# A change to a kernel

A Trainium2 kernel in raw Bass. Each change is traced through the code before it is run; then its result is given, and at the end why.

## The inputs

From the reference program:

~~~python
D_MODEL = 1024
BATCH = 1
SEQ = 256
DEPTH = 2
N_A_LAYERS = DEPTH // 2
N_B_LAYERS = DEPTH - N_A_LAYERS
D_FF = 256 * ((8 * D_MODEL // 3 + 255) // 256)
CONV_WIDTH = 3
HEAD_DIM = 64
N_HEADS = D_MODEL // (2 * HEAD_DIM)
Q_BLOCK = 128
EPS = 1e-6
LAMBDA_STD = 0.1
DEPTH_2 = 1
A_HEADS = 4
A_DK = 128
A_DV = 128
A_CHUNK = 64
A_QK_W = A_HEADS * A_DK
A_V_W = A_HEADS * A_DV
B_HEADS = 8
B_KV_GROUPS = 2
B_HPG = B_HEADS // B_KV_GROUPS
B_HEAD_DIM = 64
B_Q_W = B_HEADS * B_HEAD_DIM
B_KV_W = B_KV_GROUPS * B_HEAD_DIM
CMP_LEN = 32
CMP_STRIDE = 16
CMP_HIDDEN = 256
SEL_LEN = 64
SEL_TOPK = 16
WINDOW = 512
FORCE_SCORE = 1e4
NEG = -1e30
ROPE_THETA = 500000.0
ROT_DIM = B_HEAD_DIM // 4
D_FF_2 = 4 * D_MODEL
IN_SIZES = [A_QK_W, A_QK_W, A_V_W, A_V_W,
            B_Q_W, 6 * B_KV_W, 3 * B_HEADS,
            2 * D_MODEL]
N_IN = int(sum(IN_SIZES))
SPLIT_POINTS = [int(v) for v in np.cumsum(IN_SIZES)[:-1]]
_drawn_inputs = setup_inputs
def setup_inputs(seed=0):
    out = dict(first_inputs(seed))
    for name, value in second_inputs(seed + 1).items():
        if name != "x":
            out[name + "_2"] = value
    return out
def setup_inputs(seed=0):
    import zlib
    import numpy as np
    out = dict(_drawn_inputs(seed))
    spreads = {}
    factors = {'g_kv': 3.3,
     'g_subln': 4.71,
     'norm1_g_2': 7.3,
     'lb_param_2': 4.169,
     'hgrn_norm_g_2': 8.0,
     'cmp_pe_k_2': 23.133,
     'cmp_pe_v_2': 50.597,
     'cmp_w1_k_2': 3.743,
     'cmp_w2_k_2': 3.594,
     'norm2_g_2': 16.845,
     'final_g_2': 7.725}
    for name, (base, spread) in spreads.items():
        noise = np.random.default_rng([zlib.crc32(name.encode()), seed]).standard_normal(out[name].shape)
        drawn = base * np.exp(spread * noise) if base else spread * noise
        out[name] = __import__('jax').numpy.asarray(drawn.astype(out[name].dtype))
    for name, factor in factors.items():
        out[name] = (out[name] * factor).astype(out[name].dtype)
    return out
~~~

## The kernel

This version passes the check below. Parts that the changes do not touch are left out, as marked.

~~~python
import math
from contextlib import ExitStack
import numpy as np
import concourse.bass as bass
from concourse import mybir
from concourse.alu_op_type import AluOpType as ALU
F32 = mybir.dt.float32
F32R = mybir.dt.float32r
I32 = mybir.dt.int32
ACT = mybir.ActivationFunctionType
AX = mybir.AxisListType
P = 128
# ... lines 13 to 15 left out
S = TT * P
# ... lines 17 to 24 left out
N_IN = 5400
HGRN_H = 4
CH = 64
NCMP = (S - 32) // 16 + 1
C_Q, C_F, C_V, C_G, C_BQ = 0, 512, 1024, 1536, 2048
# ... lines 30 to 39 left out
        self.slot, self.raw_before, self.split_before = slot, raw_before, split_before
# ... lines 41 to 47 left out
    def add(self, slot, kt, cols, pieces, split=True, step=0):
# ... lines 49 to 139 left out
def two_blocks(nc, a, out, stop=None):
    ctx = ExitStack()
    with ctx:
        def sb(name, shape, dt=F32):
            return ctx.enter_context(nc.sbuf_tensor(name, shape, dt))
        def sem(name):
            return ctx.enter_context(nc.semaphore(name))
        st = plan(a)
        ent, seg = st.entries, st.segment
# ... lines 149 to 162 left out
        ident = sb("ident", [P, P])
        rows1 = proj[:, 2 * N_IN - 2 * P:2 * N_IN - P]
        rows2 = proj[0:N_SM2, 2 * N_IN - P:2 * N_IN]
        warm = sb("warm", [P, 1])
# ... lines 167 to 174 left out
        GU = ctx.enter_context(nc.psum_tensor("GU", [P, 2, 512], F32))
        DD = ctx.enter_context(nc.psum_tensor("DD", [P, 4, 512], F32))
# ... lines 177 to 180 left out
        used = [sem(f"used{i}") for i in range(4)]
        gu_ready = sem("gu_ready")
        gu_used = [sem(f"gu_used{i}") for i in range(2)]
        d_ready = sem("d_ready")
        d_used = [sem(f"d_used{i}") for i in range(2)]
        t_ready = [sem(f"t_ready{i}") for i in range(2)]
        t_used = [sem(f"t_used{i}") for i in range(2)]
# ... lines 188 to 201 left out
        ssq_ready = sem("ssq_ready")
        rs_ready = sem("rs_ready")
        act_chain, dve_chain, pool_chain = sem("act_chain"), sem("dve_chain"), sem("pool_chain")
        const_ready = sem("const_ready")
# ... lines 206 to 224 left out
        def order(name, t=1):
            return SQUARES.index(("pre3" if name == "pre4" else name, t)) + 1
# ... lines 227 to 234 left out
        def P3(lo, n, base=0, width=N_IN):
            return proj[:, base:base + TT * width].rearrange("p (t n) -> p t n", t=TT)[:, :, lo:lo + n]
# ... lines 237 to 285 left out
        def turn(base, name):
            bank = 0 if name in BANK0 else 1
# ... lines 288 to 324 left out
        amask = at[:, :, :].rearrange("p a n -> p (a n)")[:, 0:1024].rearrange("p (t n) -> p t n", t=TT)
        ya = P3(C_Q, 512)
# ... lines 327 to 332 left out
        g1x = junk[:, 768:1008].rearrange("p (h g e c) -> p h g e c", h=2, g=2, e=4)
        kd = flat.rearrange("p (i t g u d) -> p i t g u d", i=4, t=TT, g=2, u=2)
        pflat = psc[:, :, :].rearrange("p b n -> p (b n)")
        csc, pc, pcT = pflat[:, 0:240], pflat[:, 240:480], pflat[0:120, 480:736]
        merged = tmp[:, :, :]
        parts = P3(C_V + 256, S)
        gate_cols = P3(C_GATE, 24)
        def qT2(j, lo_, n_):
            return P3(C_F, 512)[:, j // 2, (j % 2) * S + lo_:(j % 2) * S + lo_ + n_]
        MIX0 = ["tq0", "tk0", "tk2", "T00", "T10", "V0", "T20", "V2", "T30", "gtk", "T40", "W2", "V4", "T50", "T60", "T70", "pcT", "V6", "fa0", "fm0", "fm2"]
        MIX1 = ["tq1", "tk1", "tk3", "T01", "T11", "V1", "T21", "T31", "gtv", "V3", "T41", "VC", "T51", "T61", "V5", "T71", "V7", "fa1", "fm1", "fm3"]
        def spot(base, name):
            bank = 0 if name in MIX0 else 1
            return base[bank] + (MIX0, MIX1)[bank].index(name) + 1
        def win_at(g):
            return seg["w_in"] + 2 * g if g < 10 else seg["w_in_end"] + 2 * (g - 10)
        def win_bank(g):
            return DD if g == 10 else GU
        gate_exp, csc_used, mg_ready = sem("gate_exp"), sem("csc_used"), sem("mg_ready")
        br_ready, br_used = [sem(f"br_ready{i}") for i in range(4)], [sem(f"br_used{i}") for i in range(4)]
# ... lines 353 to 372 left out
        def _(sp):
# ... lines 374 to 450 left out
        def _(pe):
# ... lines 452 to 483 left out
            def bank_transposes(bank, blocks, rows=P):
                if n.t[bank]:
                    pe.wait_ge(t_used[bank], n.t[bank])
# ... lines 487 to 489 left out
                mm.then_inc(t_ready[bank], 1)
# ... lines 491 to 500 left out
            def x_hi(dst, e, half, t):
                ts, m = slice(t * P, (t + 1) * P), e.cols
                pe.wait_ge(hi_done[e.slot], e.split_before + 1)
# ... lines 504 to 811 left out
            def pe_attention():
# ... lines 813 to 844 left out
                def scores(h):
                    if h >= 2:
                        pe.wait_ge(ate_done, h - 1)
                    banks = score_banks(h)
                    for half in range(2):
                        for c in range(2):
                            pick, rows = causal(half, c)
                            pe.matmul(diagonal(banks[:, c, :]), pick, rows, start=(half == 0), stop=False, skip_group_check=True)
                    for c in range(2):
                        cs = slice(64 * c, 64 * c + 64)
                        for qi in range(TT):
                            mm = pe.matmul(banks[:, c, keys(qi)], qT[cs, h, qi * P:(qi + 1) * P],
                                           kT[cs, h, 0:(qi + 1) * P], start=False, stop=True, skip_group_check=True)
                    mm.then_inc(ats_ready, 1)
                def probs_t(h):
                    pe.wait_ge(a_ready, h + 1)
                    bank_transposes(0, [(j * P, psc[:, h % 2, j * P:(j + 1) * P]) for j in range(3)])
                def values(h):
                    b, hs = h % 2, slice(h * P, (h + 1) * P)
                    pe.wait_ge(t_used[0], turn(base, f"T{h}"))
                    pe.wait_ge(t_used[1], n.t[1])
                    pe.matmul(TB[:, 1, 0:P], at[:, b, 0:P], vtok[:, 0, hs], start=True, stop=True)
                    pe.matmul(TB[:, 1, P:2 * P], at[:, b, P:2 * P], vtok[:, 0, hs], start=True, stop=False)
                    pe.matmul(TB[:, 1, P:2 * P], at[:, b, 2 * P:3 * P], vtok[:, 1, hs], start=False, stop=True)\
                        .then_inc(t_ready[1], 1)
                    n.t[1] += 1
# ... lines 871 to 937 left out
                o_blocks(1, 0, (6, 7)).then_inc(d_ready, 1)
# ... lines 939 to 946 left out
            def pe_mixers():
# ... lines 948 to 975 left out
                def win(g, part):
# ... lines 977 to 993 left out
                def kv_products():
                    wait_xt()
                    for i, bank in ((0, DD[:, 2, :]), (1, DD[:, 3, :]), (2, DD[:, 0, :])):
# ... lines 997 to 999 left out
                        for h in range(HGRN_H):
                            kc = (h // 2) * 512 + (2 * (h % 2) + t) * P
                            mm = pe.matmul(bank[:, h * P:(h + 1) * P], kltok[rows, kc:kc + P],
                                           P3(C_V, 512)[rows, t, h * P:(h + 1) * P], start=True, stop=True)
                        mm.then_inc(kv_ready, 1)
                def ho_products():
                    pe.wait_ge(st_ready, 3)
                    for t in range(TT):
                        pe.wait_ge(am_ready, t + 1)
                        bank = DD[:, 3 - t, :]
                        for h in range(HGRN_H):
                            hs = slice(h * P, (h + 1) * P)
                            mm = pe.matmul(bank[:, hs], amask[:, t, hs], P3(C_V, 512)[:, t, hs], start=True, stop=False,
                                           skip_group_check=True)
                            for i in range(2 * t, 2 * t + 2):
                                if i:
                                    r0 = CH * (i % 2)
                                    mm = pe.matmul(bank[r0:r0 + CH, hs], heads4(hq)[:, h, i * CH:(i + 1) * CH],
                                                   states[:, i - 1, hs], start=False, stop=True, skip_group_check=True)
                        mm.then_inc(ho_ready, 1)
                def q_fill(b):
                    bank_transposes(b, [((2 * j + t) * P, P3(C_BQ, 512)[:, t, (2 * b + j) * P:(2 * b + j + 1) * P])
# ... lines 1022 to 1025 left out
                def scores(u):
                    _, j, g, kk, _ = unit(u)
                    if u >= 2:
                        pe.wait_ge(exp_done, u - 1)
                    pair = DD[:, 2 * (u % 2):2 * (u % 2) + 2, :]
                    for half in range(2):
                        for c in range(2):
                            pick, rows = causal(half, c)
                            pe.matmul(diagonal(pair[:, c, :]), pick, rows, start=(half == 0), stop=False, skip_group_check=True)
                    for c in range(2):
                        cs = slice(64 * c, 64 * c + 64)
                        for qi in range(TT):
                            mm = pe.matmul(pair[:, c, keys(qi)], qT2(j, qi * P, P)[cs, :], kk[cs, g, 0:(qi + 1) * P],
                                           start=False, stop=True, skip_group_check=True)
                    mm.then_inc(sc_ready, 1)
                def probs_t(u, c):
                    pe.wait_ge(norm_ready, u + 1)
                    bank_transposes(c, [(q * P, sm[:, u % 2, c, q * P:(q + 1) * P]) for q in range(3)])
                def values(u):
                    b, vals = u % 2, unit(u)[4]
                    for c in range(2):
                        pe.wait_ge(t_used[c], spot(base, f"T{u}{c}"))
                    pe.wait_ge(t_used[b], n.t[b])
                    for c in range(2):
                        pe.matmul(TB[64 * c:64 * c + 64, b, 0:S], vals[:, 0, :], at[:, b, 3 * P * c:3 * P * c + S], start=True, stop=False)
                    for c in range(2):
                        mm = pe.matmul(TB[64 * c:64 * c + 64, b, P:S], vals[:, 1, :], at[:, b, 3 * P * c + S:3 * P * (c + 1)],
                                       start=False, stop=True)
                    mm.then_inc(t_ready[b], 1)
                    n.t[b] += 1
# ... lines 1056 to 1064 left out
                def hidden_sums(i):
                    pe.wait_ge(parts_ready, i + 1)
                    pe.wait_ge(t_used[i], n.t[i])
                    for hh in range(2):
                        mm = pe.matmul(TB[:, i, 32 * hh:32 * hh + 30], parts[:, i, hh * P:(hh + 1) * P], quads[:, 0:2 * NCMP],
                                       start=True, stop=True)
                    mm.then_inc(t_ready[i], 1)
                    n.t[i] += 1
# ... lines 1073 to 1100 left out
                def branch(q, t):
# ... lines 1102 to 1136 left out
                pe.wait_ge(t_used[0], spot(base, "tq0"))
                pe.wait_ge(t_used[1], spot(base, "tq1"))
                pe.wait_ge(mask_ready, 2)
                pe.wait_ge(t_used[0], spot(base, "tk2"))
                scores(0)
                kd_fill(3)
                pe.wait_ge(ho_copied, 2)
                scores(1)
                for t in range(TT):
                    pe.wait_ge(gu_used[t], n.gu)
                win(8, "a0")
                win(8, "a1")
                probs_t(0, 0)
                scores(2)
                probs_t(0, 1)
                win(8, "b0")
                probs_t(1, 0)
                probs_t(1, 1)
                values(0)
                win(8, "b1")
                values(1)
                scores(3)
                probs_t(2, 0)
                probs_t(2, 1)
                for t in range(TT):
                    pe.wait_ge(gu_used[t], n.gu)
                compress(0, 0)
                compress(0, 1)
                pe.wait_ge(t_used[1], spot(base, "tk3"))
                scores(4)
                values(2)
                compress(1, 0)
                compress(1, 1)
                probs_t(3, 0)
                probs_t(3, 1)
                hidden_sums(0)
                scores(5)
                pe.wait_ge(parts_ready, 2)
                win(9, "a0")
                hidden_sums(1)
                values(3)
                probs_t(4, 0)
                win(9, "a1")
                scores(6)
                pe.wait_ge(t_used[0], spot(base, "gtk"))
                keys_of_blocks()
                probs_t(4, 1)
                win(9, "b0")
                win(9, "b1")
                values(4)
                pe.wait_ge(t_used[1], spot(base, "gtv"))
                values_of_blocks()
                scores(7)
                probs_t(5, 0)
                probs_t(5, 1)
                pe.wait_ge(t_used[0], spot(base, "W2"))
                for t in range(TT):
                    pe.wait_ge(gu_used[t], n.gu)
                block_scores()
                probs_t(6, 0)
                probs_t(6, 1)
                win(10, "a0")
                values(5)
                probs_t(7, 0)
                win(10, "a1")
                block_probs_t()
                probs_t(7, 1)
                pe.wait_ge(t_used[0], spot(base, "pcT"))
                pe.wait_ge(t_used[1], spot(base, "VC"))
# ... lines 1206 to 1215 left out
                pe.wait_ge(t_used[0], spot(base, "fa0"))
                pe.wait_ge(t_used[1], spot(base, "fa1"))
# ... lines 1218 to 1236 left out
                pe.wait_ge(t_used[0], spot(base, "fm0"))
                pe.wait_ge(t_used[1], spot(base, "fm1"))
# ... lines 1239 to 1244 left out
                pe.wait_ge(t_used[0], spot(base, "fm2"))
                pe.wait_ge(t_used[1], spot(base, "fm3"))
                w_out(0, 1, 0)
                w_out(0, 1, 1).then_inc(d_ready, 1)
# ... lines 1249 to 1288 left out
                first_part(1, e0, 0, 2).then_inc(used[e0.slot], 1)
                first_part(0, e1, 1, 2).then_inc(gu_ready, 1)
                first_part(1, e1, 1, 0)
                first_part(1, e1, 1, 2).then_inc(used[e1.slot], 1)
                n.next, n.gu, n.t, n.xh = 2, 1, [1, 1], 4
            def other_columns():
                pe.wait_ge(small_loaded, SMALL_LOADS * 16)
                pe.transpose(DD[:, 3, 0:P], rows1[:, :], ident[:, :])
                pe.transpose(DD[:, 3, P:P + N_SM2], rows2[:, :], ident[0:N_SM2, 0:N_SM2]).then_inc(cols_t, 1)
            pe.wait_ge(gains_loaded, 16)
            pe.wait_ge(const_ready, 1)
            pe.transpose(DD[:, 3, 0:96], rows1[0:96, :], ident[0:96, 0:96]).then_inc(cols_t, 1)
            pe.wait_ge(x_loaded[0], 16)
            first_bank(0, 0)
            first_bank(0, 1)
            ffn("ffn0")
            pe_conv()
            ffn("ffn1")
            head()
            group("d")
            group("gu")
            for t in range(TT):
                pe.wait_ge(gu_used[t], n.gu - 1)
                pe.wait_ge(d_used[t], n.d)
# ... lines 1313 to 1322 left out
        def _(act):
            n = Places()
            n.ssq = 0
            def split(e, d=0):
                if e.split:
                    s, size = e.slot, e.kt * e.cols
                    act.wait_ge(loaded[s], (d + e.raw_before + 1) * 32)
                    if e.split_before or not isinstance(d, int):
                        act.wait_ge(used[s], d + e.split_before)
                    nc.scalar.activation(whi[s][:, 0:size], raw[s][:, 0:size], ACT.Copy).then_inc(hi_done[s], 1)
            def split_to(i):
                while n.next < min(i, len(ent)):
                    split(ent[n.next])
                    n.next += 1
# ... lines 1337 to 1343 left out
            def sumsq(name, t):
                c = ncol[name] + t
                act.wait_ge(ssq_ready, n.ssq)
                n.ssq += 1
                assert n.ssq == order(name, t)
                nc.scalar.activation(junk[:, :], x[:, t, :], ACT.Square, accum_out=ssq[:, c:c + 1]).then_inc(ssq_ready, 1)
            def post_sq(i, t, last):
                if t == 0:
                    n.d += 1
                    act.wait_ge(d_ready, n.d)
                else:
                    act.wait_ge(used[last.slot], last.split_before + 1)
                c = ncol[f"post{i}"] + t
                act.wait_ge(ssq_ready, n.ssq)
                n.ssq += 1
                assert n.ssq == order(f"post{i}", t)
                nc.scalar.activation(junk[:, :], DD[:, 2 * t:2 * t + 2, :].rearrange("p a n -> p (a n)"),
                                     ACT.Square, accum_out=ssq[:, c:c + 1]).then_inc(ssq_ready, 1)
# ... lines 1362 to 1376 left out
            def after_rows(i, pre, then):
                last = ent[seg[then] - 1]
# ... lines 1379 to 1388 left out
            def evacuate(name, seg_name, groups, dst, scale=None, first=0, later=None):
                base = seg[seg_name]
                for g in range(first, groups[0]):
# ... lines 1392 to 1395 left out
                    else:
                        n.d += 1
                        act.wait_ge(d_ready, n.d)
                        src, read = DD[:, 0, :], d_used[0]
                    if g == 0:
                        act.wait_ge(rs_ready, order(name))
# ... lines 1402 to 1410 left out
            def ffn(name, pre, i=None, pre_next=None, then="end"):
# ... lines 1412 to 1426 left out
                def gate_rows(last, t):
                    if t == 0:
                        act.wait_ge(gu_ready, gu0 + 1 + last)
                    elif not last:
                        act.wait_ge(used[first1.slot], first1.split_before + 1)
                    else:
                        act.wait_ge(used[later1.slot], later1.split_before + steps - 1)
# ... lines 1434 to 1439 left out
                def inner_low_sums(p, g, d):
                    if p == 0:
                        act.wait_ge(w_ready, d + w0 + g)
                    else:
                        act.wait_ge(used[later1.slot], d + later1.split_before + g)
# ... lines 1445 to 1486 left out
                if nd == 1:
# ... lines 1488 to 1493 left out
                    last = ent[e + 1]
# ... lines 1495 to 1548 left out
            def act_attention():
# ... lines 1550 to 1554 left out
                def exps(h):
                    b, banks = h % 2, score_banks(h)
                    if h >= 2:
                        act.wait_ge(a_ready, h - 1)
                    act.wait_ge(atm_ready, h + 1)
                    for c in range(2):
                        for qi in range(TT):
                            e = nc.scalar.activation(sm[:, b, c, keys(qi)], banks[:, c, keys(qi)], ACT.Exp,
                                                     bias=nmx[:, b, c, qi:qi + 1], accum_out=den[:, b, c, qi:qi + 1])
                    e.then_inc(ate_done, 1)
                def probs(h):
                    act.wait_ge(t_ready[0], turn(base, f"T{h}"))
                    if h >= 2:
                        act.wait_ge(t_ready[1], turn(base, f"V{h - 2}"))
                    nc.scalar.activation(at[:, h % 2, 0:3 * P], TB[:, 0, 0:3 * P], ACT.Copy).then_inc(t_used[0], 1)
# ... lines 1570 to 1625 left out
            def act_mixers():
                def group(g):
                    if g in (1, 3):
                        n.d += 1
                        act.wait_ge(d_ready, n.d)
# ... lines 1631 to 1635 left out
                    if g == 0:
                        act.wait_ge(rs_ready, order("pre7"))
                    m = ent[seg["w_in"] + 2 * g].cols
                    nc.scalar.activation(P3(512 * g, m)[:, 0, :], src[:, 0:m], ACT.Copy, scale=rcol("pre7", 0)).then_inc(read, 1)
# ... lines 1640 to 1642 left out
                nc.scalar.activation(lbe, lbt, ACT.Exp).then_inc(lbe_ready, 1)
                for g in range(3):
                    group(g)
                def bank(b):
# ... lines 1647 to 1658 left out
                nc.scalar.activation(he, hf, ACT.Exp).then_inc(e_ready, 1)
                nc.scalar.activation(hx, hf, ACT.Exp, scale=-1.0).then_inc(e_ready, 1)
                act.wait_ge(bd_ready, 1)
                nc.scalar.activation(hf, hf, ACT.Exp).then_inc(el_ready, 1)
# ... lines 1663 to 1665 left out
                nc.scalar.activation(P3(C_G, 512), P3(C_G, 512), ACT.Silu).then_inc(gates_ready, 1)
# ... lines 1667 to 1673 left out
                def evac(g):
                    n.gu += 1
                    act.wait_ge(gu_ready, n.gu)
                    m = ent[win_at(g)].cols
                    nc.scalar.activation(P3(512 * g, m)[:, 0, :], win_bank(g)[:, 0, 0:m], ACT.Copy, scale=rcol("pre7", 0)).then_inc(gu_used[0], 1)
                def gate_exps():
                    for t in range(TT):
                        act.wait_ge(gu_used[t], g6)
                    nc.scalar.activation(gate_cols, gate_cols, ACT.Exp, scale=-1.0).then_inc(gate_exp, 1)
                g6 = n.gu + 1
                def q_copy():
                    act.wait_ge(t_ready[0], spot(base, "tq0"))
                    nc.scalar.activation(P3(C_F, 512)[:, 0, :], TB[:, 0, :], ACT.Copy, scale=0.125).then_inc(t_used[0], 1)
                def kc_copy():
                    act.wait_ge(t_ready[0], spot(base, "tk0"))
# ... lines 1689 to 1691 left out
                def ks_copy():
                    act.wait_ge(t_ready[0], spot(base, "tk2"))
                    nc.scalar.activation(g1_[:, 0:512], TB[:, 0, :], ACT.Copy).then_inc(t_used[0], 1)
                def exps(u):
                    b = u % 2
                    act.wait_ge(mx_ready, u + 1)
                    for c in range(2):
                        for qi in range(TT):
                            e = nc.scalar.activation(sm[:, b, c, keys(qi)], DD[:, 2 * b + c, keys(qi)], ACT.Exp,
                                                     bias=nmx[:, b, c, qi:qi + 1], accum_out=den8[:, u, c, qi:qi + 1])
                    e.then_inc(exp_done, 1)
                def probs(u, c):
                    if u >= 2:
                        act.wait_ge(t_ready[u % 2], spot(base, f"V{u - 2}"))
                    act.wait_ge(t_ready[c], spot(base, f"T{u}{c}"))
                    nc.scalar.activation(at[:, u % 2, 3 * P * c:3 * P * (c + 1)], TB[:, c, 0:3 * P], ACT.Copy).then_inc(t_used[c], 1)
                def parts_copy(i):
                    e = ent[seg["cmp"] + 2 * i + 1]
                    act.wait_ge(lo_done[e.slot], e.raw_before + 1)
                    nc.scalar.activation(parts[:, i, :], GU[:, i, 0:S], ACT.Copy).then_inc(parts_ready, 1)
                def gelu_keys():
                    act.wait_ge(t_ready[0], spot(base, "gtk"))
                    nc.scalar.activation(g1k, TB[:, 0, 0:64].rearrange("p (h n) -> p h n", h=2)[:, :, 0:30], ACT.Gelu_apprx_tanh)\
                        .then_inc(t_used[0], 1)
                def gelu_values():
                    act.wait_ge(t_ready[1], spot(base, "gtv"))
# ... lines 1718 to 1722 left out
                def kc_block_copy():
                    act.wait_ge(t_ready[0], spot(base, "W2"))
# ... lines 1725 to 1734 left out
                def branch_done(q):
                    for e in ent[seg["branch"] + q:seg["branch"] + q + 2]:
                        act.wait_ge(used[e.slot], e.split_before + 1)
# ... lines 1738 to 1740 left out
                def high(name, k0, scale):
                    b = (k0 // 2) % 2
                    act.wait_ge(t_ready[b], spot(base, name))
# ... lines 1744 to 1756 left out
                evac(7)
                act.wait_ge(ho_ready, 1)
                nc.scalar.activation(ya[:, 0, :], DD[:, 3, :], ACT.Copy).then_inc(ho_copied, 1)
                split_to(win_at(9) + 1)
                ks_copy()
                split_to(win_at(9) + 1 + 1)
                exps(0)
                exps(1)
                probs(0, 0)
                probs(0, 1)
                exps(2)
                probs(1, 0)
                probs(1, 1)
                evac(8)
                probs(2, 0)
                probs(2, 1)
                exps(3)
                parts_copy(0)
                probs(3, 0)
                probs(3, 1)
                parts_copy(1)
                exps(4)
                gelu_keys()
                gelu_values()
                split_to(win_at(10) + 1)
                probs(4, 0)
                exps(5)
                split_to(win_at(10) + 1 + 1)
                kc_block_copy()
                split_to(seg["branch"] + 0 + 1)
                probs(4, 1)
                evac(9)
                exps(6)
                probs(5, 0)
                probs(5, 1)
                exps(7)
                probs(6, 0)
                probs(6, 1)
                act.wait_ge(cmx_ready, 1)
                nc.scalar.activation(csc, csc, ACT.Exp).then_inc(cexp_ready, 1)
                probs(7, 0)
                act.wait_ge(t_ready[0], spot(base, "pcT"))
                nc.scalar.activation(pcT, TB[0:120, 0, 0:S], ACT.Copy).then_inc(t_used[0], 1)
                probs(7, 1)
                split_to(seg["branch"] + 1 + 1)
                act.wait_ge(used[ga.slot], ga.split_before + 1)
                high("fa0", 0, col2[:, R_HG:R_HG + 1])
                high("fa1", 2, col2[:, R_HG:R_HG + 1])
                evac(10)
                split_to(seg["branch"] + 2 + 1)
                act.wait_ge(used[gb.slot], gb.split_before + 1)
# ... lines 1808 to 1810 left out
                split_to(seg["branch"] + 3 + 1)
# ... lines 1812 to 1824 left out
            act.wait_ge(const_ready, 1)
# ... lines 1826 to 1875 left out
        def _(dve):
# ... lines 1877 to 1882 left out
            def split(e, d=0):
                if e.split:
                    s, size = e.slot, e.kt * e.cols
                    dve.wait_ge(hi_done[s], d + e.split_before + 1)
                    nc.vector.tensor_tensor(wlo[s][:, 0:size], raw[s][:, 0:size], whi[s][:, 0:size].bitcast(F32),
                                            ALU.subtract).then_inc(lo_done[s], 1)
            def split_to(i):
                while n.next < min(i, len(ent)):
                    split(ent[n.next])
                    n.next += 1
            def prep_bank(cols, t, b):
                n.t[b] += 1
                n.xh += 1
                dve.wait_ge(xh_done, n.xh)
                ts = slice(t * P, (t + 1) * P)
                for kk in range(4):
                    k = 4 * b + kk
                    ins = nc.vector.scalar_tensor_tensor(
                        out=xl[:, k, ts], in0=TB[:, b, kk * P:(kk + 1) * P], scalar=cols(k),
                        in1=xh[:, k, ts].bitcast(F32), op0=ALU.mult, op1=ALU.subtract)
                ins.then_inc(t_used[b], 1)
            def post_tmp(i, t):
                if t == 0:
                    n.d += 1
                    dve.wait_ge(gain_loaded[i % 2], 16 * (i // 2 + 1))
                dve.wait_ge(ssq_ready, order(f"post{i}", t))
                for nn in range(2):
                    cs = slice(512 * nn, 512 * nn + 512)
                    ins = nc.vector.scalar_tensor_tensor(out=tmp[:, t, cs], in0=DD[:, 2 * t + nn, :], scalar=HALF[i],
                                                         in1=gain[:, i % 2, cs], op0=ALU.mult, op1=ALU.mult)
                ins.then_inc(d_used[t], 1)
            def post_x(i, t, nn):
                if nn == 0:
                    dve.wait_ge(rs_ready, order(f"post{i}", t))
                    dve.wait_ge(d_used[t], n.d)
                cs = slice(512 * nn, 512 * nn + 512)
                nc.vector.scalar_tensor_tensor(out=x[:, t, cs], in0=tmp[:, t, cs], scalar=rcol(f"post{i}", t),
                                               in1=x[:, t, cs], op0=ALU.mult, op1=ALU.add).then_inc(x_ready, 1)
            def enter(pre, then, i=None):
                if i is not None:
                    post_tmp(i, 1)
                    post_x(i, 1, 0)
                    post_x(i, 1, 1)
                if pre != "pre0":
                    split_to(seg[then] + 3)
                for b in range(2):
                    prep_bank(PRE[pre], 1, b)
                split_to(seg[then] + (3 if then[:2] == "ff" else 4))
            def after_rows(i, pre, then):
                split_to(seg[then] + 1)
                post_tmp(i, 0)
                post_x(i, 0, 0)
                post_x(i, 0, 1)
                split_to(seg[then] + 2)
                for b in range(2):
                    prep_bank(PRE[pre], 0, b)
                enter(pre, then, i)
            def add_rows(t, last):
                if t == 0:
                    n.d += 1
                    dve.wait_ge(d_ready, n.d)
                else:
                    dve.wait_ge(used[last.slot], last.split_before + 1)
# ... lines 1946 to 1948 left out
            def evacuate(name, seg_name, groups, dst, scale=None, after=None, first=0, later=None):
                base = seg[seg_name]
                dve.wait_ge(rs_ready, order(name))
                if scale is not None:
                    dve.wait_ge(r8_ready, 1)
                for g in range(first, groups[0]):
                    e = ent[base + 2 * g + 1]
                    dve.wait_ge(used[e.slot], e.split_before + 1)
# ... lines 1957 to 1974 left out
            def ffn(name, pre, i=None, pre_next=None, then="end"):
# ... lines 1976 to 1985 left out
                def hidden_rows(last, t):
                    if nd == 1:
                        dve.wait_ge(sg_done[t], sg0 + 1 + last)
# ... lines 1989 to 1991 left out
                    else:
                        dve.wait_ge(gu_used[t], gu0 + 1 + last)
# ... lines 1994 to 2026 left out
                dve.wait_ge(rs_ready, order(pre, 0) if pre == "pre0" else order(pre))
# ... lines 2028 to 2068 left out
            def dve_setup():
                dve.wait_ge(cols_ready, 2)
                nc.vector.tensor_scalar(gsub, col2[:, R_SUB:R_SUB + 1], 1.0 - LAMBDA_INIT, None, ALU.mult).then_inc(gsub_ready, 1)
                dve.wait_ge(const_ready, 1)
# ... lines 2073 to 2123 left out
            def dve_attention():
# ... lines 2125 to 2129 left out
                def maxima(h):
                    b, banks = h % 2, score_banks(h)
                    if h >= 2:
                        dve.wait_ge(ate_done, h - 1)
                    dve.wait_ge(ats_ready, h + 1)
                    for qi in range(TT):
                        ins = nc.vector.tensor_reduce(nmx[:, b, :, qi], banks[:, :, keys(qi)], AX.X, ALU.max, negate=True)
                    ins.then_inc(atm_ready, 1)
# ... lines 2138 to 2230 left out
            def dve_mixers():
# ... lines 2232 to 2294 left out
                def evac(g):
                    e = ent[win_at(g) + 1]
                    dve.wait_ge(used[e.slot], e.split_before + 1)
                    n.gu += 1
                    nc.vector.tensor_scalar(P3(512 * g, e.cols)[:, 1, :], win_bank(g)[:, 1, 0:e.cols], rcol("pre7", 1),
                                            None, ALU.mult).then_inc(gu_used[1], 1)
                def chunk_states():
                    banks = [DD[:, 2, :], DD[:, 3, :], DD[:, 0, :]]
                    for i in range(3):
# ... lines 2304 to 2306 left out
                        else:
                            dve.wait_ge(st_ready, i)
                            for h in range(HGRN_H):
                                hs = slice(h * P, (h + 1) * P)
# ... lines 2311 to 2322 left out
                def q_copy():
                    dve.wait_ge(t_ready[1], spot(base, "tq1"))
                    nc.vector.tensor_scalar(P3(C_F, 512)[:, 1, :], TB[:, 1, :], 0.125, None, ALU.mult).then_inc(t_used[1], 1)
                def vc_copy():
                    dve.wait_ge(t_ready[1], spot(base, "tk1"))
# ... lines 2328 to 2330 left out
                def kw_copy():
                    dve.wait_ge(t_ready[1], spot(base, "tk3"))
# ... lines 2333 to 2343 left out
                def blocks(i):
                    c2, f_, r0 = ((kc2, ff_k, R_PEK), (vc2, ff_v, R_PEV))[i]
                    dve.wait_ge(t_used[i], spot(base, ("tk0", "tk1")[i]))
                    dve.wait_ge(hss_ready, 1)
                    by = c2.rearrange("p g (c s) -> p s g c", s=16)
                    for half in range(2):
                        ins = nc.vector.tensor_tensor(
                            f_[:, 8 * half:8 * half + 8, :, :], by[:, 0:16:2, :, half:half + 15],
                            col2[:, r0 + 8 * half:r0 + 8 * half + 8].unsqueeze(2).unsqueeze(3).broadcast_to([P, 8, 2, 15]), ALU.add)
                    ins.then_inc(ffk_ready, 1)
# ... lines 2354 to 2357 left out
                def maxima(u):
                    b = u % 2
                    dve.wait_ge(sc_ready, u + 1)
                    for qi in range(TT):
                        ins = nc.vector.tensor_reduce(nmx[:, b, :, qi], DD[:, 2 * b:2 * b + 2, keys(qi)], AX.X, ALU.max, negate=True)
                    ins.then_inc(mx_ready, 1)
                def normalise(u):
                    br, j, g, _, _ = unit(u)
                    b = u % 2
                    dve.wait_ge(exp_done, u + 1)
                    chain(nc.vector.reciprocal(rdn8[:, u, :, :], den8[:, u, :, :]))
                    gv = gate_cols[:, :, 3 * 2 * j + br + 1:3 * (2 * j + 2):3].rearrange("p t i -> p i t")
                    chain(nc.vector.tensor_tensor(wgt8[:, u, :, :], rdn8[:, u, :, :], gv, ALU.mult))
                    p4 = sm[:, b, :, :].rearrange("p c (k n) -> p c k n", n=P)
                    for q, ks in ((0, slice(0, 1)), (1, slice(1, 3))):
                        ins = nc.vector.tensor_tensor(p4[:, :, ks, :], p4[:, :, ks, :],
                                                      wgt8[:, u, :, q:q + 1].unsqueeze(3).broadcast_to([P, 2, q + 1, P]), ALU.mult)
                    ins.then_inc(norm_ready, 1)
                def outputs(u):
                    br, j, b = unit(u)[0], unit(u)[1], u % 2
                    dve.wait_ge(t_ready[b], spot(base, f"V{u}"))
                    if br == 0:
                        nc.vector.tensor_copy(yT[:, j, :], TB[:, b, 0:S]).then_inc(t_used[b], 1)
                    else:
                        dve.wait_ge(t_used[b], spot(base, f"V{j}"))
                        nc.vector.tensor_tensor(yT[:, j, :], yT[:, j, :], TB[:, b, 0:S], ALU.add).then_inc(t_used[b], 1)
                def block_values_diag():
                    dve.wait_ge(t_ready[1], spot(base, "VC"))
# ... lines 2386 to 2410 left out
                def block_outputs(b):
                    dve.wait_ge(oc_ready, 1)
                    for u in range(2):
                        dve.wait_ge(t_used[u], spot(base, f"V{4 + 2 * b + u}"))
                    y2 = yT[:, 2 * b:2 * b + 2, :].rearrange("p k n -> p (k n)")
                    nc.vector.tensor_tensor(y2, y2, GU[:, b, :], ALU.add).then_inc(yb_ready, 1)
# ... lines 2417 to 2421 left out
                def merge_a(nn, t):
# ... lines 2423 to 2426 left out
                    else:
                        dve.wait_ge(used[e.slot], e.split_before + 1)
                    src = (GU if nn == 0 else DD)[:, t, :]
                    nc.vector.tensor_tensor(merged[:, t, cs], src, P3(C_MG + 512 * nn, 512)[:, t, :], ALU.mult).then_inc(br_used[nn], 1)
                def merge_b(nn, t):
# ... lines 2432 to 2435 left out
                    else:
                        dve.wait_ge(used[e.slot], e.split_before + 1)
# ... lines 2438 to 2460 left out
                split_to(win_at(8) + 1 + 1)
# ... lines 2462 to 2466 left out
                split_to(win_at(9) + 1)
                evac(7)
                maxima(0)
                head_squares()
                maxima(1)
                normalise(0)
                kw_copy()
                normalise(1)
                maxima(2)
                blocks(0)
                normalise(2)
                outputs(0)
                split_to(win_at(9) + 1 + 1)
                evac(8)
                outputs(1)
                maxima(3)
                blocks(1)
                head_norms()
                maxima(4)
                normalise(3)
                outputs(2)
                dve.wait_ge(gates_ready, 1)
                nc.vector.tensor_tensor(ya, ya, P3(C_G, 512), ALU.mult).then_inc(ya_ready, 1)
                normalise(4)
                outputs(3)
                maxima(5)
                split_to(win_at(10) + 1)
                split_to(win_at(10) + 1 + 1)
                normalise(5)
                maxima(6)
                split_to(seg["branch"] + 0 + 1)
                evac(9)
                outputs(4)
                block_values_diag()
                maxima(7)
                normalise(6)
                block_softmax_1()
                block_softmax_2()
                normalise(7)
                block_softmax_3()
                outputs(5)
                block_outputs(0)
                outputs(6)
                outputs(7)
                block_outputs(1)
                low("fa0", 0, col2[:, R_HG:R_HG + 1])
                low("fa1", 2, col2[:, R_HG:R_HG + 1])
                evac(10)
                split_to(seg["branch"] + 1 + 1)
                low_sums(0)
                split_to(seg["branch"] + 2 + 1)
                low_sums(1)
                merge_a(0, 0)
                split_to(seg["branch"] + 3 + 1)
# ... lines 2521 to 2629 left out
        def _(pool):
            count = [0]
            def chain(ins):
                count[0] += 1
                ins.then_inc(pool_chain, 1)
                pool.wait_ge(pool_chain, count[0])
# ... lines 2636 to 2638 left out
            def norms(first, last):
                for i in range(order(first, 0) - 1, order(last)):
                    c = ncol[SQUARES[i][0]] + SQUARES[i][1]
                    pool.wait_ge(ssq_ready, i + 1)
                    norm(1, ssq[:, c:c + 1], msq[:, c:c + 1], rs[:, c:c + 1], D, rs_ready)
            done = [0]
            def row_columns(name):
                pool.wait_ge(rs_ready, order(name))
# ... lines 2647 to 2739 left out
~~~

## The check

Each version is built for the chip and then run in the instruction-level simulator with its race detector on. The run must end, and the outputs must be finite and agree with the reference within bounds. A version can fail by a data race, a semaphore race, a deadlock, NaN or inf, wrong values, a read of memory that it has not written, or a refusal by the build. The simulator fills memory that was never written with NaN and refuses most reads of bytes that still belong to an earlier tile.

## Change 1, to the kernel above

~~~diff
--- before.py
+++ after.py
@@ -1901,11 +1901,14 @@
                         out=xl[:, k, ts], in0=TB[:, b, kk * P:(kk + 1) * P], scalar=cols(k),
                         in1=xh[:, k, ts].bitcast(F32), op0=ALU.mult, op1=ALU.subtract)
                 ins.then_inc(t_used[b], 1)
-            def post_tmp(i, t):
+            def post_tmp(i, t, last=None):
                 if t == 0:
                     n.d += 1
                     dve.wait_ge(gain_loaded[i % 2], 16 * (i // 2 + 1))
-                dve.wait_ge(ssq_ready, order(f"post{i}", t))
+                if t == 0:
+                    dve.wait_ge(d_ready, n.d)
+                else:
+                    dve.wait_ge(used[last.slot], last.split_before + 1)
                 for nn in range(2):
                     cs = slice(512 * nn, 512 * nn + 512)
                     ins = nc.vector.scalar_tensor_tensor(out=tmp[:, t, cs], in0=DD[:, 2 * t + nn, :], scalar=HALF[i],
@@ -1920,7 +1923,7 @@
                                                in1=x[:, t, cs], op0=ALU.mult, op1=ALU.add).then_inc(x_ready, 1)
             def enter(pre, then, i=None):
                 if i is not None:
-                    post_tmp(i, 1)
+                    post_tmp(i, 1, ent[seg[then] - 1])
                     post_x(i, 1, 0)
                     post_x(i, 1, 1)
                 if pre != "pre0":
~~~

### Trace

1. The diff, hunk by hunk.
- Hunk 1, DVE `post_tmp`: gains a `last` argument. `dve.wait_ge(ssq_ready, order(f"post{i}", t))` is removed. In its place stand `dve.wait_ge(d_ready, n.d)` for t == 0 and `dve.wait_ge(used[last.slot], last.split_before + 1)` for t == 1. It touches PSUM banks DD[:, 0..3], SBUF `tmp` and `gain`, and semaphores `ssq_ready`, `d_ready`, `used[]`, `d_used[]`.
- Hunk 2, DVE `enter`: `post_tmp(i, 1, ent[seg[then] - 1])` supplies `last`.

2. Does the call build? `after_rows` calls `post_tmp(i, 0)` with `last=None`, and the t == 0 branch never reads `last`. `enter` passes an entry for t == 1. ACT's `after_rows` forms the same entry, `last = ent[seg[then] - 1]`, so `.slot` and `.split_before` exist. No operand, shape or allocation changes. Other callers, if any, lie in left-out lines.

3. Are the new waits met, and do they cover the TensorE write? ACT's `post_sq` does `n.d += 1; act.wait_ge(d_ready, n.d)` for t == 0 and `act.wait_ge(used[last.slot], last.split_before + 1)` for t == 1. DVE's `post_tmp` does `n.d += 1` before its new wait. DVE's `n.d` already serves as the `d_ready` count in `add_rows`, and as the `d_used` count in `post_x`. If both engines count the same D groups, DVE waits for the value that ACT waits for. TensorE's increments sit on matmuls, for example `w_out(0, 1, 1).then_inc(d_ready, 1)`, and matmuls complete in program order. The old DVE wait needed ACT's Square, which needed these same increments, so the new waits are met no later than the old one. No cycle arises, and the DD data has landed before DVE reads it.

4. What did the removed wait order? `ssq_ready` reaches `order(f"post{i}", t)` when this instruction completes: `nc.scalar.activation(junk[:, :], DD[:, 2 * t:2 * t + 2, :]..., ACT.Square, accum_out=ssq[:, c:c + 1]).then_inc(ssq_ready, 1)`. DVE therefore read DD only after ACT had finished reading the same banks.

5. Trip t = 0, by hand. ACT reads DD[:, 0:2, :], banks 0 and 1 of DD, all 128 partitions, 1024 fp32 per partition. DVE reads `DD[:, 2 * t + nn, :]`: nn = 0 gives bank 0 and nn = 1 gives bank 1, all 128 partitions, 512 fp32 each. One `d_ready` increment now releases both engines. ACT's other wait, `act.wait_ge(ssq_ready, n.ssq)`, concerns the previous square and says nothing about DVE. DVE's other waits, `gain_loaded` and `hi_done` inside `split_to(seg[then] + 1)`, concern a DMA and ACT's weight copies. No printed line orders the Square after the DVE read. No printed line orders the DVE read after the Square either. The position of ACT's splits relative to `post_sq` is in left-out lines.

6. Is a read against a read harmless in PSUM? The Trainium skill, "PSUM — Partial Sum Buffer", states that two different engines on one bank × quadrant at once raise `PSUM_COLLISION`, ScalarE read with VectorE read included. It adds that colliding readers mostly get wrong data. Both reads span all four quadrants of banks 0 and 1. ACT streams 1024 elements and DVE streams 2 × 512, released by the same increment. Both start in bank 0, so the pair is an unordered bank conflict.

7. Trip t = 1. ACT reads DD[:, 2:4, :] and DVE reads banks 2 and 3, both after `used[last.slot] >= last.split_before + 1`. Before it, DVE runs `post_x(i, 0, ·)`, which waits for `rs_ready` at `order(post i, 0)`, and then `prep_bank` for tile 0. These follow the t = 0 Square. The t = 1 Square has count `order(post i, 1)`, and DVE waits on that only afterwards, in `post_x(i, 1, 0)`. Whether `xh_done` or `hi_done` orders it indirectly depends on ACT lines left out. The same pattern repeats for every i that goes through `after_rows`, first to last.

8. Is the reuse of DD still guarded? `ins.then_inc(d_used[t], 1)` used to imply that both readers were done, since DVE followed ACT. Now it covers DVE alone. A TensorE write gated only by `pe.wait_ge(d_used[t], n.d)` could land while the Square still reads. TensorE's next products may also wait on prepared x, which passes through `rs_ready` and so through the Square. Those waits are left out, so this fault stays only possible.

9. Is `tmp` free when written earlier? `merged = tmp[:, :, :]` is read before `w_out` completes, by lines partly left out. The new waits still follow the D matmuls. The earlier `post_x` reads are on DVE and carry `x_ready` increments. That buffer likely loses nothing.

10. Weighing. The build is unchanged in substance, the waits are satisfiable, and each value matches ACT's. The first fault is the pair in steps 5 and 6: ACT's Square and DVE's `scalar_tensor_tensor` on DD banks 0 and 1 with no ordering, present on every schedule from the first `post_tmp(i, 0)`. The weakened `d_used` comes later and is only possible. A pass would need read-against-read in a bank to go unflagged, or an indirect order in unseen lines. The forecast is a data race as a PSUM bank conflict.

Verdict before the run: it fails with a data race (chance of passing: 17 in 100).

### Result

The version failed with a data race.

~~~text
PsumBankConflict: PSUM bank conflict (core 0): Activation READ(DD) and the earlier DVE READ(DD) both use PSUM bank 2, partitions 0-31, and nothing orders them: the earlier instruction is DVE instruction #96 and engine Activation is only synchronized with DVE instructions through #94.
Prior Instruction I-7336 : DVE TensorScalarPtr wait:S[d_ready]>=1 out=[dt.float32@tmp_set:[[2048, 128], [1, 512]]] in=[dt.float32@DD_set:[[2048, 128], [1, 512]], 0.5, dt.float32@gain_set:[[2048, 128], [1, 512]]] op0=AluOpType.mult reverse0=False op1=AluOpType.mult reverse1=False apply_transpose=False is_tensor_scalar_addr=False is_scalar_tensor_tensor=True is_tensor_tensor_scan=False negate_second_output=False 
Current Instruction I-6040 : ACT Activation wait:S[ssq_ready]>=2 out=[dt.float32@junk_set:[[1024, 128], [1, 1024]], dt.float32@ssq_set+2:[[40, 128], [1, 1]]] in=[dt.float32@DD_set:[[2048, 128], [1, 1024]], 0, 1, 0] func=ActivationFunctionType.Square  update:S[ssq_ready]++1
~~~

## Trying a fix

Step 5 found this pair. DVE #96, released by `d_ready>=1`, is the first `post_tmp` read; Activation, released by `ssq_ready>=2`, is the Square over `DD`, known only through DVE #94. Tile 0 needs a handover from DVE to ACT; step 7's tile 1 needs the ACT-to-DVE order stated.

~~~diff
--- before.py
+++ after.py
@@ -1352,4 +1352,5 @@
                     n.d += 1
                     act.wait_ge(d_ready, n.d)
+                    act.wait_ge(d_used[0], n.d)
                 else:
                     act.wait_ge(used[last.slot], last.split_before + 1)
@@ -1910,4 +1911,5 @@
                 else:
                     dve.wait_ge(used[last.slot], last.split_before + 1)
+                    dve.wait_ge(ssq_ready, order(f"post{i}", t))
                 for nn in range(2):
                     cs = slice(512 * nn, 512 * nn + 512)
~~~

Tile 0 goes DVE first, then the Square; tile 1 goes Square first, as in the passing kernel. The new risk is a cycle if ACT's split for `seg[then]` stands after `post_sq(i, 0)`, but the message has DVE reading before the Square, past its `hi_done` wait. `d_used[0]` no longer covers the Square; TensorE likely reaches DD again only through new x and `rs_ready`. The weight lies on a pass. Chance of passing: 80 in 100.

The patched version passed the check.

The run confirms that the printed pair is ordered and that the new `d_used[0]` wait closes no cycle; the patched version was not run on a chip. It cures tile 0 but gives up starting the Square beside DVE's read. "Tile 0 needs a handover from DVE to ACT" is too strong: either order would serve. At tile 1 the restored `ssq_ready` wait makes the `used` wait redundant and takes back that half of the change. That tile 1 "needs" this order is also more than is shown: either order would serve, and no run tested whether left-out lines already order its two reads.

## Why change 1 failed

The rule: two different engines may not touch one PSUM bank × quadrant unordered, reads included. The checker enforces it, and the Trainium skill, "PSUM — Partial Sum Buffer", states it.

In the passing kernel `dve.wait_ge(ssq_ready, order(f"post{i}", t))` held DVE until the Square completed.

A chip would be harmed whenever the reads overlap in time: the skill page reports `PSUM_COLLISION` and mostly wrong read data (not run for this kernel).

The trace in hindsight. Steps 4 to 6 decided it and hold. Their banks 0 and 1 count within DD; the message prints bank 2, likely DD's first bank after the two banks of `GU`.

The failing result settles both doubts of step 10: the checker flags two readers, and no left-out line orders this pair.

In the patched version `d_used[0]` still counts DVE's read alone, and the run passed. For tile 0 the possible fault of step 8 therefore did not appear: other waits order the Square before TensorE's next writes to those banks, likely through `rs_ready` and the new x. For tile 1 steps 7 and 8 stay untested, because the patch restores the wait there.

To carry over. When a wait on another reader's completion is replaced by a wait on the producing matmul, check whether ScalarE and VectorE then read the same PSUM bank × quadrant with nothing between them. Either reader may go first. Check also whether the release semaphore, or another chain of waits, still covers both readers.
